# Two transformer layers: four-branch token mixer followed by routed mixture of experts

A Trainium2 kernel in Tile, and a series of changes to it. Each change is traced through the code, then its result is given.

For each of two layers, `mixer` computes four branches (stick-breaking attention, convolution, latent attention with rotary tables, and forget-gate attention) over 512 tokens, gates and sums them, projects, normalizes and computes router logits. Large products run on TensorE with operands split into a high and a low float32r part, accumulate in PSUM banks, and are evacuated by ScalarE and VectorE; weights stream through the `raw`, `wh` and `wl` rings of pool `wts`. `dispatch` sorts the 1024 token choices by expert into `xs` with one-hot matmuls. `experts` runs 32 blocks at register-held offsets, plus a runtime loop for experts with more than 128 choices, and stores to `ys_dram`, from which `combine` gathers two rows per token. Tile generates all semaphores from the accesses to each tile, and pools opened and closed on the left and right sides share the SBUF space.

## The inputs

The reference program's inputs, by name, type and shape:

~~~text
x: float32 [1, 512, 1024]
positions: int32 [1, 512]
w_in: float32 [2, 1024, 6564]
b_gate: float32 [2, 4096]
b_forget: float32 [2, 4]
mla_q_norm: float32 [2, 256]
mla_kv_norm: float32 [2, 128]
mla_w_uq: float32 [2, 256, 384]
mla_w_ukv: float32 [2, 128, 512]
conv_w: float32 [2, 31, 256]
conv_b: float32 [2, 256]
conv_ln_g: float32 [2, 256]
conv_ln_b: float32 [2, 256]
w_branch: float32 [2, 4, 256, 1024]
w_o: float32 [2, 1024, 1024]
ln1_g: float32 [2, 1024]
ln1_b: float32 [2, 1024]
w_router_group: float32 [2, 1024, 4]
b_router_group: float32 [2, 4]
w_router_expert: float32 [2, 1024, 32]
b_router_expert: float32 [2, 32]
w_exp_gate: float32 [2, 32, 1024, 256]
w_exp_up: float32 [2, 32, 1024, 256]
w_exp_down: float32 [2, 32, 256, 1024]
ln2_g: float32 [2, 1024]
ln2_b: float32 [2, 1024]
~~~

## The kernel

This version passes the check below.

~~~python
from contextlib import ExitStack
import numpy as np
import concourse.bass as bass
import concourse.tile as tile
from concourse import mybir
from concourse._compat import with_exitstack
F32 = mybir.dt.float32
F32R = mybir.dt.float32r
BF = mybir.dt.bfloat16
I32 = mybir.dt.int32
AF = mybir.ActivationFunctionType
OP = mybir.AluOpType
AX = mybir.AxisListType
ENG = mybir.EngineType
PSUM = bass.MemoryType.PSUM
DRAM = bass.MemoryType.DRAM
L = 2
S = 512
D = 1024
KD = D // 128
ALPHA = float((2.0 * L) ** 0.25)
EPS = 1e-5
NEG = -1e30
NE = 32
SLOTS = 1024
CAP = 128
BOUND = "offsets follow from counts of the router's choices, which add up to the number of slots"
C_ID, C_SUF, C_STRICT, C_STEP, C_CAUS, C_DIAG, C_PRE, C_MISC = 0, 128, 256, 384, 896, 1024, 1152, 1280
NC_COLS = C_MISC + 48
P_GB, P_CW, P_CB, P_CG, P_CBETA, P_QN, P_KN, P_RB = 0, 32, 94, 96, 98, 100, 102, 103
NP_COLS = 105
TWO_PI_HI = 6.28125
TWO_PI_MID = float(np.float32(2 * np.pi - 6.28125) // np.float32(2.0 ** -20) * 2.0 ** -20)
TWO_PI_LO = float(2 * np.pi - 6.28125 - TWO_PI_MID)
MAGIC = float(1.5 * 2 ** 23)
class Op:
    def __init__(self, f=None, h=None, l=None):
        self.f, self.h, self.l = f, h, l
    def __getitem__(self, ix):
        g = lambda a: None if a is None else a[ix]
        return Op(g(self.f), g(self.h), g(self.l))
def consts_array():
    c = np.zeros((128, NC_COLS), np.float32)
    i = np.arange(128)
    c[:, C_ID:C_ID + 128] = np.eye(128)
    c[:, C_SUF:C_SUF + 128] = -1.0 * (i[:, None] >= i[None, :])
    c[:, C_STRICT:C_STRICT + 128] = i[None, :] > i[:, None]
    c[:, C_STEP:C_STEP + 512] = i[:, None] <= np.arange(512)[None, :]
    c[:, C_CAUS:C_CAUS + 128] = NEG * (i[None, :] > i[:, None])
    c[:, C_DIAG:C_DIAG + 128] = NEG * (i[:, None] >= i[None, :])
    c[:, C_PRE:C_PRE + 128] = i[:, None] < i[None, :]
    inv = np.array([1.0, 0.5623413324356079, 0.3162277638912201, 0.17782793939113617, 0.10000000149011612,
                    0.05623413249850273, 0.03162277489900589, 0.017782794311642647, 0.009999999776482582,
                    0.005623413249850273, 0.003162277629598975, 0.0017782794311642647, 0.0010000000474974513,
                    0.000562341301701963, 0.0003162277571391314, 0.00017782794020604342], np.float32)
    c[:, C_MISC] = inv[i % 16]
    c[:, C_MISC + 1] = np.where(i % 32 < 16, -1.0, 1.0)
    c[:, C_MISC + 2] = EPS
    c[:, C_MISC + 3] = np.pi / 2
    c[:, C_MISC + 4:C_MISC + 12] = 8 - np.arange(8)
    c[:, C_MISC + 12:C_MISC + 16] = 4 - np.arange(4)
    c[:, C_MISC + 16:C_MISC + 48] = np.arange(32)
    return c
@with_exitstack
def mixer_moe_kernel(ctx: ExitStack, tc: tile.TileContext, a, out, dbg=None):
    nc = tc.nc
    PE, ACT, DVE, POOL, SP = nc.tensor, nc.scalar, nc.vector, nc.gpsimd, nc.sync
    consts = ctx.enter_context(tc.tile_pool(name="consts", bufs=1))
    wts = ctx.enter_context(tc.tile_pool(name="wts", bufs=1))
    small = ctx.enter_context(tc.tile_pool(name="small", bufs=2))
    ps = ctx.enter_context(tc.tile_pool(name="ps", bufs=2, space=PSUM))
    dram = ctx.enter_context(tc.tile_pool(name="dram", bufs=1, space=DRAM))
    RAW_BUFS = 4
    HL_BUFS = 4
    UB = 26
    def pool(name, side="left"):
        p = tc.tile_pool(name=name, bufs=1, side=side, reuse_waits="tile")
        return p, p.__enter__()
    def close(p):
        p.__exit__(None, None, None)
    def mm(o, x, y, start, stop):
        if x.h is not None and y.h is not None:
            PE.matmul(o, x.h, y.h, start=start, stop=False)
            PE.matmul(o, x.h, y.l, start=False, stop=False)
            PE.matmul(o, x.l, y.h, start=False, stop=stop)
        else:
            PE.matmul(o, x.f, y.f, start=start, stop=stop)
    def group(o, pairs):
        for i, (x, y) in enumerate(pairs):
            mm(o, x, y, i == 0, i == len(pairs) - 1)
    def split(h, l, src):
        ACT.activation(h, src, AF.Copy)
        DVE.tensor_tensor(l, src, h, op=OP.subtract)
    def pbank(tag, bufs):
        return ps.tile([128, 512], F32, name="ps_" + tag, tag=tag, bufs=bufs)
    def ps_mm():
        return pbank("mm", 3)
    def ps_s():
        return pbank("s", 2)
    def ps_t():
        return pbank("t", 2)
    def ps_y():
        return pbank("y", 1)
    def raw_tile():
        return wts.tile([128, 2048], F32, name="raw", tag="raw", bufs=RAW_BUFS)
    def load_raw(src, n=2048):
        r = raw_tile()
        SP.dma_start(r[:, :n], src)
        return r
    def split_chunk(src):
        n = src.shape[-1]
        h = wts.tile([128, 1024], F32R, name="wh", tag="wh", bufs=HL_BUFS)
        l = wts.tile([128, 1024], F32R, name="wl", tag="wl", bufs=HL_BUFS)
        split(h[:, :n], l[:, :n], src)
        return h[:, :n], l[:, :n]
    def split_group(raw, c):
        hs = []
        for q in range(2):
            h, l = split_chunk(raw[:, q * 4 * c:(q + 1) * 4 * c])
            hs.append((h.rearrange("p (k c) -> p k c", c=c), l.rearrange("p (k c) -> p k c", c=c)))
        return lambda k, c0, c1: Op(h=hs[k // 4][0][:, k % 4, c0:c1], l=hs[k // 4][1][:, k % 4, c0:c1])
    cst = consts.tile([128, NC_COLS], F32, name="cst")
    SP.dma_start(cst, a["consts"])
    ident = cst[:, C_ID:C_ID + 128]
    neg_suf = cst[:, C_SUF:C_SUF + 128]
    strict = cst[:, C_STRICT:C_STRICT + 128]
    step = cst[:, C_STEP:C_STEP + 512]
    eps_t = cst[:, C_MISC + 2:C_MISC + 3]
    bfc = consts.tile([128, 4, 128], BF, name="bfc")
    for j, c0 in enumerate((C_ID, C_CAUS, C_DIAG, C_PRE)):
        DVE.tensor_copy(bfc[:, j], cst[:, c0:c0 + 128])
    id_b, caus_b, diag_b, pre_b = (bfc[:, j] for j in range(4))
    ones_b = consts.tile([128, 128], BF, name="ones_b")
    DVE.memset(ones_b, 1.0)
    ones_n = consts.tile([128, 128], F32, name="ones_n")
    DVE.memset(ones_n, -1.0)
    ones_256 = consts.tile([128, 128], F32, name="ones_256")
    DVE.memset(ones_256, 1.0 / 256)
    ones_128 = consts.tile([128, 128], F32, name="ones_128")
    DVE.memset(ones_128, 1.0 / 128)
    x_dram = dram.tile([S, D], F32, name="x_dram")
    x1_dram = dram.tile([S, D], F32, name="x1_dram")
    ys_dram = dram.tile([SLOTS + CAP, D], F32, name="ys_dram")
    cos_t = consts.tile([128, S], F32, name="cos_t")
    sin_t = consts.tile([128, S], F32, name="sin_t")
    def rope_tables():
        with tc.tile_pool(name="rope", bufs=1) as rp:
            pi = rp.tile([128, S], I32, name="pi")
            SP.dma_start(pi, a["positions"].to_broadcast([128, S]))
            ang = rp.tile([128, S], F32, name="ang")
            DVE.tensor_copy(ang, pi)
            DVE.tensor_scalar(ang, ang, cst[:, C_MISC:C_MISC + 1], None, op0=OP.mult)
            def reduced(dst, quarter):
                n = rp.tile([128, S], F32, name="n")
                r = rp.tile([128, S], F32, name="r")
                DVE.tensor_scalar(n, ang, float(1 / (2 * np.pi)), quarter / 4.0, op0=OP.mult, op1=OP.add)
                DVE.tensor_scalar(n, n, MAGIC, None, op0=OP.add)
                DVE.tensor_scalar(n, n, -MAGIC, None, op0=OP.add)
                DVE.scalar_tensor_tensor(r, n, -TWO_PI_HI, ang, op0=OP.mult, op1=OP.add)
                DVE.scalar_tensor_tensor(r, n, -TWO_PI_MID, r, op0=OP.mult, op1=OP.add)
                DVE.scalar_tensor_tensor(r, n, -TWO_PI_LO, r, op0=OP.mult, op1=OP.add)
                if quarter:
                    DVE.tensor_scalar(r, r, float(np.pi / 2), None, op0=OP.add)
                DVE.tensor_scalar(r, r, float(np.pi), float(-np.pi), op0=OP.min, op1=OP.max)
                ACT.activation(dst, r, AF.Sin)
            reduced(cos_t, 1)
            reduced(sin_t, 0)
            DVE.tensor_scalar(sin_t, sin_t, cst[:, C_MISC + 1:C_MISC + 2], None, op0=OP.mult)
    rope_tables()
    def mixer(l, xpool, xh, xl):
        par = small.tile([128, NP_COLS], F32, name="par")
        SP.dma_start(par, a["params"][l])
        ypool, yp = pool("ypool")
        yh = yp.tile([128, 4, 2, S], F32R, name="yh")
        yl = yp.tile([128, 4, 2, S], F32R, name="yl")
        X = Op(h=xh, l=xl)
        att, ap = pool("att")
        def zgroup(g, evac):
            raw = load_raw(a["wz"][l, g])
            w = split_group(raw, 256)
            for c in range(2):
                p = ps_mm()
                group(p, [(w(k, c * 128, c * 128 + 128), X[:, k]) for k in range(KD)])
                evac(c, p)
        def tmp(name="u", n=S):
            return ap.tile([128, n], F32, name=name, tag="u" if n == S else name, bufs=UB if n == S else 2)
        qk_tile = tmp
        def v_put(v, t, p):
            if t % 2 == 0:
                v.append(tmp("v"))
            ACT.activation(v[t // 2][:, t % 2 * 256:t % 2 * 256 + 256], p[:, :256], AF.Copy)
        def v_get(v, t, h):
            return v[t // 2][:, t % 2 * 256 + h * 64:t % 2 * 256 + h * 64 + 64]
        def vgroup(src):
            v = []
            w = split_group(load_raw(src), 256)
            for t in range(4):
                p = ps_mm()
                group(p[:, :256], [(X[:, k, t * 128:(t + 1) * 128], w(k, 0, 256)) for k in range(KD)])
                v_put(v, t, p)
            return v
        def y_out(n, pr, p):
            split(yh[:, n, pr], yl[:, n, pr], p)
        def stick_breaking():
            v = vgroup(a["w_sbv"][l])
            q, k = [], []
            def ev_q(c, p):
                t = qk_tile()
                ACT.activation(t, p, AF.Copy, scale=0.125)
                q.append(t)
            def ev_k(c, p):
                t = qk_tile()
                DVE.tensor_copy(t, p)
                k.append(t)
            zgroup(0, ev_q)
            zgroup(1, ev_k)
            for pr in range(2):
                py = ps_y()
                for hh in range(2):
                    h = pr * 2 + hh
                    lo, hi = hh * 64, hh * 64 + 64
                    at = [None] * 4
                    acc = None
                    for kt in (3, 2, 1, 0):
                        n = S - kt * 128
                        pz = ps_s()
                        PE.matmul(pz[:, :n], k[pr][lo:hi, kt * 128:(kt + 1) * 128], q[pr][lo:hi, kt * 128:],
                                  start=True, stop=True)
                        e = tmp("sb_e")
                        ACT.activation(e[:, :n], pz[:, :n], AF.Abs)
                        ACT.activation(e[:, :n], e[:, :n], AF.Exp, scale=-1.0)
                        ACT.activation(e[:, :n], e[:, :n], AF.Ln, bias=1.0)
                        spl = tmp("sb_sp")
                        DVE.scalar_tensor_tensor(spl[:, :n], pz[:, :n], 0.0, e[:, :n], op0=OP.max, op1=OP.add)
                        DVE.tensor_tensor(spl[:, :128], spl[:, :128], strict, op=OP.mult)
                        PE.matmul(pz[:, :n], neg_suf, spl[:, :n], start=False, stop=False, skip_group_check=True)
                        if acc is not None:
                            PE.matmul(pz[:, 128:n], ones_n, acc[:, :n - 128], start=False, stop=False,
                                      skip_group_check=True)
                        PE.matmul(pz[:, :128], id_b, diag_b, start=False, stop=True, skip_group_check=True)
                        at[kt] = tmp("pt")
                        ACT.activation(at[kt][:, :n], pz[:, :n], AF.Exp)
                        if kt:
                            nacc = tmp("sb_acc")
                            if acc is None:
                                DVE.tensor_copy(nacc[:, :n], spl[:, :n])
                            else:
                                DVE.tensor_copy(nacc[:, :128], spl[:, :128])
                                DVE.tensor_tensor(nacc[:, 128:n], spl[:, 128:n], acc[:, :n - 128], op=OP.add)
                            acc = nacc
                    for kt in range(4):
                        PE.matmul(py[lo:hi, kt * 128:], v_get(v, kt, h), at[kt][:, :S - kt * 128],
                                  start=kt == 0, stop=kt == 3)
                y_out(1, pr, py)
        def softmax_attention(n, qh, kh, rows, scale, v):
            for pr in range(2):
                py = ps_y()
                for hh in range(2):
                    h = pr * 2 + hh
                    pq = []
                    for qt in range(4):
                        m = (qt + 1) * 128
                        p = ps_s()
                        PE.matmul(p[:, :m], qh[h][:rows, qt * 128:m], kh[h][:rows, :m], start=True, stop=False)
                        PE.matmul(p[:, m - 128:m], id_b, caus_b, start=False, stop=True)
                        mx = small.tile([128, 4], F32, name="mx", bufs=4)
                        DVE.tensor_reduce(mx[:, 0:1], p[:, :m], axis=AX.X, op=OP.max)
                        DVE.tensor_scalar(mx[:, 1:2], mx[:, 0:1], -scale, None, op0=OP.mult)
                        e = tmp("p")
                        ACT.activation(e[:, :m], p[:, :m], AF.Exp, scale=scale, bias=mx[:, 1:2],
                                       accum_out=mx[:, 2:3])
                        DVE.reciprocal(mx[:, 3:4], mx[:, 2:3])
                        DVE.tensor_scalar(e[:, :m], e[:, :m], mx[:, 3:4], None, op0=OP.mult)
                        pq.append(e)
                    lo, hi = hh * 64, hh * 64 + 64
                    for kt in range(4):
                        m = S - kt * 128
                        p = ps_t()
                        for qt in range(kt, 4):
                            PE.transpose(p[:, (qt - kt) * 128:(qt - kt + 1) * 128],
                                         pq[qt][:, kt * 128:(kt + 1) * 128], ident)
                        t = tmp("pt")
                        if kt % 2:
                            DVE.tensor_copy(t[:, :m], p[:, :m])
                        else:
                            ACT.activation(t[:, :m], p[:, :m], AF.Copy)
                        PE.matmul(py[lo:hi, kt * 128:], v_get(v, kt, h), t[:, :m],
                                  start=kt == 0, stop=kt == 3)
                y_out(n, pr, py)
        def rms(z, nt, ones, dst):
            p = ps_mm()
            for c in range(nt):
                sq = tmp("sq")
                ACT.activation(sq, z[c][0], AF.Square)
                PE.matmul(p, ones, sq, start=c == 0, stop=c == nt - 1)
            rs = tmp("rs")
            ACT.activation(rs, p, AF.Sqrt, bias=eps_t)
            DVE.reciprocal(rs, rs)
            for c in range(nt):
                DVE.scalar_tensor_tensor(dst[c], z[c][0], z[c][1], rs, op0=OP.mult, op1=OP.mult)
        def mla():
            zq, zk = [], []
            def ev(lst, col):
                def f(c, p):
                    t = qk_tile()
                    DVE.tensor_copy(t, p)
                    lst.append((t, par[:, col + c:col + c + 1]))
                return f
            zgroup(2, ev(zq, P_QN))
            raw = load_raw(a["w_ckv"][l], KD * 196)
            w = split_group(raw, 196)
            p = ps_mm()
            group(p, [(w(k, 0, 128), X[:, k]) for k in range(KD)])
            ev(zk, P_KN)(0, p)
            p = ps_mm()
            group(p[:68], [(w(k, 128, 196), X[:, k]) for k in range(KD)])
            ACT.activation(f[64:68], p[64:68], AF.Identity, bias=par[64:68, P_RB + 1:P_RB + 2])
            kr = tmp("kr")
            kr2 = tmp("kr2")
            DVE.tensor_tensor(kr[:32], p[:32], cos_t[:32], op=OP.mult)
            DVE.tensor_tensor(kr2[:32], p[32:64], sin_t[32:64], op=OP.mult)
            DVE.tensor_tensor(kr[:32], kr[:32], kr2[:32], op=OP.add)
            wu = load_raw(a["w_uqkv"][l], 1536)
            wk = wu[:, 1024:1536]
            qn = [z[0] for z in zq]
            rms(zq, 2, ones_256, qn)
            kn = [zk[0][0]]
            rms(zk, 1, ones_128, kn)
            v = []
            for t in range(4):
                p = ps_mm()
                PE.matmul(p[:, :256], kn[0][:, t * 128:(t + 1) * 128], wk[:, 256:512], start=True, stop=True)
                v_put(v, t, p)
            qh = [tmp("qh") for h in range(4)]
            kh = [tmp("kh") for h in range(4)]
            def qmm(c):
                p = ps_mm()
                for k in range(2):
                    PE.matmul(p, wu[:, k * 512 + c * 128:k * 512 + (c + 1) * 128], qn[k], start=k == 0, stop=k == 1)
                return p
            for c in range(2):
                p = qmm(c)
                ACT.activation(qh[2 * c][:64], p[:64], AF.Copy)
                ACT.activation(qh[2 * c + 1][:64], p[64:128], AF.Copy)
                p = ps_mm()
                PE.matmul(p, wk[:, c * 128:(c + 1) * 128], kn[0], start=True, stop=True)
                DVE.tensor_copy(kh[2 * c][:64], p[:64])
                DVE.tensor_copy(kh[2 * c + 1][:64], p[64:128])
            r1 = tmp("r1")
            r2 = tmp("r2")
            DVE.tensor_tensor(r1, qmm(2), cos_t, op=OP.mult)
            DVE.tensor_tensor(r2, qmm(3), sin_t, op=OP.mult)
            for h in range(4):
                DVE.tensor_tensor(qh[h][64:96], r1[32 * h:32 * h + 32], r2[32 * h:32 * h + 32], op=OP.add)
                ACT.activation(kh[h][64:96], kr[:32], AF.Copy)
            softmax_attention(0, qh, kh, 96, float(96 ** -0.5), v)
        def conv():
            s = [None, None]
            aa = [None, None]
            def ev_a(c, p):
                aa[c] = tmp("cv_a")
                ACT.activation(aa[c], p, AF.Copy)
            def ev_g(c, p):
                s[c] = tmp("cv_s")
                ACT.activation(s[c], p, AF.Sigmoid)
            zgroup(3, ev_a)
            zgroup(4, ev_g)
            acc = []
            for c in range(2):
                hp = tmp("cv_h", S + 30)
                DVE.memset(hp[:, :30], 0.0)
                DVE.tensor_tensor(hp[:, 30:], aa[c], s[c], op=OP.mult)
                t = tmp("cv_acc")
                DVE.tensor_scalar(t, hp[:, :S], par[:, P_CW + c * 31:P_CW + c * 31 + 1],
                                  par[:, P_CB + c:P_CB + c + 1], op0=OP.mult, op1=OP.add)
                for j in range(1, 31):
                    DVE.scalar_tensor_tensor(t, hp[:, j:j + S], par[:, P_CW + c * 31 + j:P_CW + c * 31 + j + 1], t,
                                             op0=OP.mult, op1=OP.add)
                acc.append(t)
            p = ps_mm()
            for c in range(2):
                PE.matmul(p, ones_256, acc[c], start=c == 0, stop=c == 1)
            for c in range(2):
                DVE.tensor_tensor(acc[c], acc[c], p, op=OP.subtract)
            p = ps_mm()
            for c in range(2):
                sq = tmp("sq")
                ACT.activation(sq, acc[c], AF.Square)
                PE.matmul(p, ones_256, sq, start=c == 0, stop=c == 1)
            rs = tmp("rs")
            ACT.activation(rs, p, AF.Sqrt, bias=eps_t)
            DVE.reciprocal(rs, rs)
            for c in range(2):
                DVE.tensor_tensor(acc[c], acc[c], rs, op=OP.mult)
                y = tmp("cv_y")
                ACT.activation(y, acc[c], AF.Silu, scale=par[:, P_CG + c:P_CG + c + 1],
                               bias=par[:, P_CBETA + c:P_CBETA + c + 1])
                split(yh[:, 2, c], yl[:, 2, c], y)
        def fox():
            v = vgroup(a["w_foxv"][l])
            qh = [tmp("qh") for h in range(4)]
            kh = [tmp("kh") for h in range(4)]
            def ev_q(c, p):
                ACT.activation(qh[2 * c][:64], p[:64], AF.Copy)
                ACT.activation(qh[2 * c + 1][:64], p[64:128], AF.Copy)
            def ev_k(c, p):
                DVE.tensor_copy(kh[2 * c][:64], p[:64])
                DVE.tensor_copy(kh[2 * c + 1][:64], p[64:128])
            zgroup(5, ev_q)
            zgroup(6, ev_k)
            e = tmp("fe")
            ACT.activation(e[64:68], f[64:68], AF.Abs)
            ACT.activation(e[64:68], e[64:68], AF.Exp, scale=-1.0)
            ACT.activation(e[64:68], e[64:68], AF.Ln, bias=1.0)
            DVE.scalar_tensor_tensor(f[64:68], f[64:68], 0.0, e[64:68], op0=OP.min, op1=OP.subtract)
            p = ps_t()
            for t in range(4):
                PE.transpose(p[:, t * 4:t * 4 + 4], f[64:68, t * 128:(t + 1) * 128], ident[64:68, 64:68])
            lf = tmp("lf")
            lf = lf.rearrange("p (t c) -> p t c", c=128)
            DVE.memset(lf, 0.0)
            DVE.tensor_copy(lf[:, :, 0:128:32], p[:, :16].rearrange("p (t c) -> p t c", c=4))
            p = ps_mm()
            for t in range(4):
                PE.matmul(p[:, t * 128:], lf[:, t], step[:, :S - t * 128], start=t == 0, stop=t == 3)
            for h in range(4):
                ACT.activation(kh[h][64:65], p[32 * h:32 * h + 1], AF.Copy, scale=-8.0)
                DVE.memset(qh[h][64:65], 1.0)
            softmax_attention(3, qh, kh, 65, 0.125, v)
        f = tmp("f")
        stick_breaking()
        conv()
        mla()
        fox()
        close(att)
        if dbg is not None and l == 0:
            SP.dma_start(dbg["yh"], yh.bitcast(F32))
        mpool, mp = pool("mpool", "right")
        mh = mp.tile([128, KD, S], F32R, name="mh")
        ml = mp.tile([128, KD, S], F32R, name="ml")
        with tc.tile_pool(name="gate", bufs=2, reuse_waits="tile") as gp:
            for j in range(KD):
                if j % 2 == 0:
                    wb = load_raw(a["w_branch"][l, j // 2])
                wbh, wbl = split_chunk(wb[:, j % 2 * 1024:j % 2 * 1024 + 1024])
                WB = Op(h=wbh.rearrange("p (c d) -> p c d", d=128), l=wbl.rearrange("p (c d) -> p c d", d=128))
                Y = Op(h=yh, l=yl)
                m = gp.tile([128, S], F32, name="m")
                for g in range(2):
                    raw = load_raw(a["wz"][l, 7 + 2 * j + g])
                    w = split_group(raw, 256)
                    for c in range(2):
                        n = 2 * g + c
                        p = ps_mm()
                        group(p, [(w(k, c * 128, c * 128 + 128), X[:, k]) for k in range(KD)])
                        sg = gp.tile([128, S], F32, name="sg", bufs=3)
                        ACT.activation(sg, p, AF.Sigmoid, bias=par[:, P_GB + 4 * j + n:P_GB + 4 * j + n + 1])
                        p2 = ps_s()
                        group(p2, [(WB[:, 2 * n + c2], Y[:, n, c2]) for c2 in range(2)])
                        if n == 0:
                            DVE.tensor_tensor(m, p2, sg, op=OP.mult)
                        else:
                            DVE.tensor_tensor(sg, p2, sg, op=OP.mult)
                            DVE.tensor_tensor(m, m, sg, op=OP.add)
                split(mh[:, j], ml[:, j], m)
        if dbg is not None and l == 0:
            SP.dma_start(dbg["mh"], mh.bitcast(F32))
        M = Op(h=mh, l=ml)
        close(ypool)
        close(xpool)
        hpool, hp_ = pool("hpool")
        rh = hp_.tile([128, 4, D], F32R, name="rh")
        rl = hp_.tile([128, 4, D], F32R, name="rl")
        lg = hp_.tile([128, 4, 36], F32, name="lg")
        rpool, rp = pool("rpool")
        r = [rp.tile([128, D], F32, name=f"r{t}") for t in range(4)]
        xsrc = a["x"] if l == 0 else x_dram
        for t in range(4):
            SP.dma_start(r[t], xsrc[t * 128:(t + 1) * 128])
        lng = rp.tile([128, D], F32, name="lng")
        lnb = rp.tile([128, D], F32, name="lnb")
        SP.dma_start(lng, a["ln1_g"][l:l + 1].to_broadcast([128, D]))
        SP.dma_start(lnb, a["ln1_b"][l:l + 1].to_broadcast([128, D]))
        for q in range(4):
            raw = load_raw(a["w_o"][l, q])
            w = split_group(raw, 256)
            for t in range(4):
                p = ps_mm()
                group(p[:, :256], [(M[:, k, t * 128:(t + 1) * 128], w(k, 0, 256)) for k in range(KD)])
                DVE.scalar_tensor_tensor(r[t][:, q * 256:(q + 1) * 256], r[t][:, q * 256:(q + 1) * 256], ALPHA,
                                         p[:, :256], op0=OP.mult, op1=OP.add)
        close(mpool)
        def layernorm(x, g, b):
            st = small.tile([128, 2, 6], F32, name="st", bufs=4)
            mv = small.tile([128, 4], F32, name="mv", bufs=4)
            for c in range(2):
                DVE.bn_stats(st[:, c], x[:, c * 512:(c + 1) * 512])
            DVE.bn_aggr(mv[:, 0:2], st)
            ACT.activation(mv[:, 2:3], mv[:, 1:2], AF.Sqrt, bias=eps_t)
            DVE.reciprocal(mv[:, 2:3], mv[:, 2:3])
            DVE.tensor_scalar(x, x, mv[:, 0:1], mv[:, 2:3], op0=OP.subtract, op1=OP.mult)
            DVE.tensor_tensor(x, x, g, op=OP.mult)
            DVE.tensor_tensor(x, x, b, op=OP.add)
        wr = rp.tile([128, KD, 36], F32, name="wr")
        SP.dma_start(wr, a["w_router"][l])
        lgT = rp.tile([36, S], F32, name="lgT")
        for t in range(4):
            layernorm(r[t], lng, lnb)
            SP.dma_start(x1_dram[t * 128:(t + 1) * 128], r[t])
            if dbg is not None and l == 0:
                SP.dma_start(dbg["x1"][t * 128:(t + 1) * 128], r[t])
            split(rh[:, t], rl[:, t], r[t])
            xt = rp.tile([128, KD, 128], F32, name="xt", bufs=2)
            for hf in range(2):
                p = ps_t()
                for k in range(4):
                    PE.transpose(p[:, k * 128:(k + 1) * 128], r[t][:, (hf * 4 + k) * 128:(hf * 4 + k + 1) * 128], ident)
                (ACT.copy if hf else DVE.tensor_copy)(xt[:, hf * 4:hf * 4 + 4], p.rearrange("p (k c) -> p k c", c=128))
            p = ps_mm()
            for k in range(KD):
                PE.matmul(p[:36, :128], wr[:, k], xt[:, k], start=k == 0, stop=k == KD - 1)
            ACT.activation(lgT[:, t * 128:(t + 1) * 128], p[:36, :128], AF.Identity, bias=par[:36, P_RB:P_RB + 1])
            p = ps_mm()
            PE.transpose(p[:, :36], lgT[:, t * 128:(t + 1) * 128], ident[:36, :36])
            DVE.tensor_copy(lg[:, t], p[:, :36])
        close(rpool)
        return hpool, rh, rl, lg
    def bc(x, shape):
        return x.to_broadcast(shape)
    def route(l, lg, rt):
        T = lambda name, shape, dt=F32: rt.tile([128] + list(shape), dt, name=name)
        rev8 = cst[:, C_MISC + 4:C_MISC + 12]
        rev4 = cst[:, C_MISC + 12:C_MISC + 16]
        io32 = cst[:, C_MISC + 16:C_MISC + 48]
        def first_max(e, rev, n, name):
            mx = T(name + "m", [4, 1])
            DVE.tensor_reduce(mx[:, :, 0], e, axis=AX.X, op=OP.max)
            eq = T(name + "q", [4, n])
            DVE.tensor_tensor(eq, e, bc(mx, [128, 4, n]), op=OP.is_ge)
            DVE.tensor_tensor(eq, eq, bc(rev[:, None, :], [128, 4, n]), op=OP.mult)
            mi = T(name + "i", [4, 1])
            DVE.tensor_reduce(mi[:, :, 0], eq, axis=AX.X, op=OP.max)
            DVE.tensor_tensor(eq, eq, bc(mi, [128, 4, n]), op=OP.is_equal)
            return mx, eq
        def softmax_exp(x, n, name):
            mx = T(name + "x", [4, 1])
            DVE.tensor_reduce(mx[:, :, 0], x, axis=AX.X, op=OP.max)
            e = T(name + "e", [4, n])
            DVE.tensor_tensor(e, x, bc(mx, [128, 4, n]), op=OP.subtract)
            ACT.activation(e, e, AF.Exp)
            return e
        ge = softmax_exp(lg[:, :, 0:4], 4, "g")
        gm, gsel = first_max(ge, rev4, 4, "gs")
        gsum = T("gsum", [4, 1])
        DVE.tensor_reduce(gsum[:, :, 0], ge, axis=AX.X, op=OP.add)
        prod = T("prod", [4, 4, 8])
        for t in range(4):
            DVE.tensor_tensor(prod[:, t], lg[:, t, 4:36].rearrange("p (g j) -> p g j", j=8),
                              bc(gsel[:, t, :, None], [128, 4, 8]), op=OP.mult)
        ig = T("ig", [4, 8])
        DVE.tensor_reduce(ig, prod.rearrange("p t g j -> p t j g"), axis=AX.X, op=OP.add)
        ee = softmax_exp(ig, 8, "e")
        m1, s1 = first_max(ee, rev8, 8, "t1")
        e2 = T("e2", [4, 8])
        DVE.scalar_tensor_tensor(e2, s1, -2.0, ee, op0=OP.mult, op1=OP.add)
        m2, s2 = first_max(e2, rev8, 8, "t2")
        den = T("den", [4, 1])
        DVE.tensor_tensor(den, m1, m2, op=OP.add)
        DVE.tensor_tensor(den, den, gsum, op=OP.mult)
        DVE.reciprocal(den, den)
        DVE.tensor_tensor(den, den, gm, op=OP.mult)
        w1 = small.tile([128, 4, 1], F32, name="w1")
        w2 = small.tile([128, 4, 1], F32, name="w2")
        DVE.tensor_tensor(w1, m1, den, op=OP.mult)
        DVE.tensor_tensor(w2, m2, den, op=OP.mult)
        o1 = T("o1", [4, 4, 8])
        o2 = T("o2", [4, 4, 8])
        for t in range(4):
            for o, s_ in ((o1, s1), (o2, s2)):
                DVE.tensor_tensor(o[:, t], bc(gsel[:, t, :, None], [128, 4, 8]), bc(s_[:, t, None, :], [128, 4, 8]),
                                  op=OP.mult)
        o1 = o1.rearrange("p t g j -> p t (g j)")
        o2 = o2.rearrange("p t g j -> p t (g j)")
        ob = T("ob", [4, NE], BF)
        DVE.tensor_tensor(ob, o1, o2, op=OP.add)
        pre = T("pre", [4, NE], BF)
        DVE.memset(pre[:, 0], 0.0)
        DVE.tensor_copy(pre[:, 1], ob[:, 0])
        for t in (2, 3):
            DVE.tensor_tensor(pre[:, t], pre[:, t - 1], ob[:, t - 1], op=OP.add)
        osum = T("osum", [NE])
        DVE.tensor_tensor(osum, pre[:, 3], ob[:, 3], op=OP.add)
        ones_f = T("ones_f", [1])
        DVE.memset(ones_f, 1.0)
        pc = ps_mm()
        PE.matmul(pc[:32, 0:1], osum, ones_f, start=True, stop=True)
        cn = T("cn", [4])
        DVE.tensor_copy(cn[:32, 0:1], pc[:32, 0:1])
        DVE.tensor_scalar(cn[:32, 1:2], cn[:32, 0:1], float(CAP), None, op0=OP.is_gt)
        DVE.tensor_scalar(cn[:32, 2:3], cn[:32, 0:1], float(2 * CAP), None, op0=OP.is_gt)
        DVE.tensor_tensor(cn[:32, 1:2], cn[:32, 1:2], cn[:32, 2:3], op=OP.add)
        DVE.tensor_scalar(cn[:32, 2:3], cn[:32, 0:1], float(3 * CAP), None, op0=OP.is_gt)
        DVE.tensor_tensor(cn[:32, 1:2], cn[:32, 1:2], cn[:32, 2:3], op=OP.add)
        cnb = T("cnb", [2, 128])
        DVE.tensor_copy(cnb[:32, 0], bc(cn[:32, 0:1], [32, 128]))
        DVE.tensor_copy(cnb[:32, 1], bc(cn[:32, 1:2], [32, 128]))
        ustri = cst[:32, C_PRE:C_PRE + 32]
        id32 = ident[:32, :32]
        pst = ps_mm()
        for q, (lh, rh) in enumerate(((cnb[:32, 0], ustri), (cnb[:32, 0], id32), (cnb[:32, 1], ustri),
                                      (cnb[:32, 1], id32))):
            PE.matmul(pst[:, q * 32:(q + 1) * 32], lh, rh, start=True, stop=True)
        tb = T("tb", [4, NE])
        DVE.tensor_copy(tb, pst[:, :128].rearrange("p (q e) -> p q e", e=NE))
        pr = ps_mm()
        prv = pr[:, :128].rearrange("p (t e) -> p t e", e=NE)
        PE.matmul(pr[:, :128], pre_b, ob.rearrange("p t e -> p (t e)"), start=True, stop=False)
        PE.matmul(pr[:, :128], ones_b, pre.rearrange("p t e -> p (t e)"), start=False, stop=True)
        sl = T("sl", [4, NE])
        DVE.tensor_tensor(sl, prv, bc(tb[:, 0:1, :], [128, 4, NE]), op=OP.add)
        slot = small.tile([128, 2, 4], F32, name="slot")
        for q, o in enumerate((o1, o2)):
            DVE.tensor_tensor(o, o, sl, op=OP.mult)
            DVE.tensor_reduce(slot[:, q], o, axis=AX.X, op=OP.add)
        sloti = small.tile([128, 2, 4], I32, name="sloti")
        DVE.tensor_copy(sloti, slot)
        regs = small.tile([1, 84], I32, name="regs")
        DVE.memset(regs, 0)
        DVE.tensor_copy(regs[:, 0:64], tb[0:1, 0:2].rearrange("p q e -> p (q e)"))
        lim = T("lim", [NE])
        DVE.tensor_tensor(lim[:1], tb[:1, 2], tb[:1, 3], op=OP.add)
        DVE.tensor_copy(regs[:, 64:65], lim[:1, 31:32])
        ja = T("ja", [8, NE])
        jb = T("jb", [8, NE])
        j8 = T("j8", [8, 1])
        DVE.tensor_scalar(j8[:, :, 0], rev8, -1.0, 8.0, op0=OP.mult, op1=OP.add)
        B3 = [1, 8, NE]
        DVE.tensor_tensor(ja[:1], bc(j8[:1], B3), bc(tb[:1, 2:3, :], B3), op=OP.subtract)
        DVE.tensor_tensor(jb[:1], bc(lim[:1, None, :], B3), bc(j8[:1], B3), op=OP.is_gt)
        sel = T("sel", [8, NE])
        DVE.tensor_scalar(sel[:1], ja[:1], 0.0, None, op0=OP.is_ge)
        DVE.tensor_tensor(sel[:1], sel[:1], jb[:1], op=OP.mult)
        DVE.tensor_scalar(ja[:1], ja[:1], -float(CAP), -float(CAP), op0=OP.mult, op1=OP.add)
        DVE.tensor_tensor(ja[:1], ja[:1], bc(tb[:1, 0:1, :], B3), op=OP.add)
        DVE.tensor_tensor(ja[:1], ja[:1], bc(tb[:1, 1:2, :], B3), op=OP.add)
        DVE.tensor_tensor(ja[:1], ja[:1], sel[:1], op=OP.mult)
        DVE.tensor_tensor(jb[:1], sel[:1], bc(io32[:1, None, :], B3), op=OP.mult)
        ov = T("ov", [2, 8])
        DVE.tensor_reduce(ov[:1, 0], ja[:1], axis=AX.X, op=OP.add)
        DVE.tensor_reduce(ov[:1, 1], jb[:1], axis=AX.X, op=OP.add)
        DVE.tensor_copy(regs[:, 66:82], ov[:1].rearrange("p a b -> p (a b)"))
        return w1, w2, slot, sloti, regs
    def dispatch(l, rh, rl, lg):
        spool, sp_ = pool("spool", "right")
        xs = sp_.tile([128, 2, KD, SLOTS + CAP], F32R, name="xs")
        with tc.tile_pool(name="route", bufs=1, reuse_waits="tile") as rt:
            w1, w2, slot, sloti, regs = route(l, lg, rt)
            if dbg is not None and l == 0:
                SP.dma_start(dbg["regs"], regs)
                SP.dma_start(dbg["sloti"], sloti)
            DVE.memset(xs[:, :, :, SLOTS:].bitcast(F32), 0.0)
            io = rt.tile([128, 512], F32, name="io")
            POOL.iota(io, pattern=[[1, 512]], base=0, channel_multiplier=0, allow_small_or_imprecise_dtypes=True)
            for hf in range(2):
                e = rt.tile([128, 4, 512], F32R, name="e", bufs=1)
                for t in range(4):
                    sh = rt.tile([128, 2], F32, name="sh", bufs=2)
                    DVE.tensor_scalar(sh, slot[:, :, t], float(-512 * hf), None, op0=OP.add)
                    e1 = rt.tile([128, 512], F32, name="e1", bufs=2)
                    DVE.tensor_scalar(e1, io, sh[:, 0:1], None, op0=OP.is_equal)
                    DVE.scalar_tensor_tensor(e[:, t], io, sh[:, 1:2], e1, op0=OP.is_equal, op1=OP.add)
                for k in range(KD):
                    p = ps_mm()
                    for t in range(4):
                        PE.matmul(p, rh[:, t, k * 128:(k + 1) * 128], e[:, t], start=t == 0, stop=False)
                        PE.matmul(p, rl[:, t, k * 128:(k + 1) * 128], e[:, t], start=False, stop=t == 3)
                    split(xs[:, 0, k, hf * 512:(hf + 1) * 512], xs[:, 1, k, hf * 512:(hf + 1) * 512], p)
        return spool, xs, w1, w2, sloti, regs
    def experts(l, xs, regs, xp):
        def block(load_gu, load_d, off_dve, off_sp, cnt):
            raws = [load_gu(0), load_gu(1), load_d()]
            xw = xp.tile([128, 2, KD, CAP], F32R, name="xw", tag="xw", bufs=2)
            DVE.tensor_copy(xw, xs[:, :, :, bass.ds(off_dve, CAP)])
            X = Op(h=xw[:, 0], l=xw[:, 1])
            p = ps_mm()
            i = 0
            for c in range(2):
                for q in range(2):
                    h, lo = split_chunk(raws[c][:, q * 1024:(q + 1) * 1024])
                    for kk in range(2):
                        k = c * 4 + q * 2 + kk
                        mm(p, X[:, k], Op(h=h[:, kk * 512:(kk + 1) * 512], l=lo[:, kk * 512:(kk + 1) * 512]),
                           k == 0, k == KD - 1)
            sg = xp.tile([128, 256], F32, name="sg", tag="sg", bufs=2)
            ACT.activation(sg, p[:, :256], AF.Silu)
            DVE.tensor_tensor(sg, sg, p[:, 256:512], op=OP.mult)
            pt = ps_t()
            for c in range(2):
                PE.transpose(pt[:, c * 128:(c + 1) * 128], sg[:, c * 128:(c + 1) * 128], ident)
            ht = xp.tile([128, 2, 128], F32, name="ht", tag="ht", bufs=2)
            ACT.activation(ht, pt[:, :256].rearrange("p (c n) -> p c n", n=128), AF.Copy)
            ob = xp.tile([128, D], F32, name="ob", tag="ob", bufs=2)
            for hf in range(2):
                p = ps_s()
                for c in range(2):
                    PE.matmul(p, ht[:, c], raws[2][:, c * 1024 + hf * 512:c * 1024 + (hf + 1) * 512],
                              start=c == 0, stop=c == 1)
                if hf:
                    DVE.tensor_copy(ob[:, 512:], p)
                else:
                    ACT.activation(ob[:, :512], p, AF.Copy)
            if cnt is None:
                SP.dma_start(ys_dram[bass.ds(off_sp, CAP)], ob)
            else:
                SP.dma_start(ys_dram[bass.ds(off_sp, 64)], ob[:64])
                SP.dma_start(ys_dram[bass.ds(off_sp + 64, 64)], ob[64:], cond=cnt > 64)
        def val(col, engines, hi):
            return nc.values_load(regs[0:1, col], engines=engines, min_val=0, max_val=hi,
                                  skip_runtime_bounds_check_because=BOUND)
        for e in range(NE):
            v = val(slice(e, e + 1), (ENG.DVE, ENG.SP), SLOTS)
            cnt = val(slice(32 + e, 33 + e), (ENG.SP,), SLOTS)
            block(lambda c, e=e: load_raw(a["w_gu"][l, e, :, c * 2048:(c + 1) * 2048]),
                  lambda e=e: load_raw(a["w_dn"][l, e]), v, v, cnt)
        nv = nc.values_load(regs[0:1, 64:65], min_val=0, max_val=7, skip_runtime_bounds_check_because=BOUND)
        with tc.For_i(0, nv, 1) as j:
            v = val(bass.ds(j + 66, 1), (ENG.DVE, ENG.SP), SLOTS)
            ev = val(bass.ds(j + 74, 1), (ENG.SP,), NE - 1)
            block(lambda c: load_raw(a["w_gu"][l][bass.ds(ev, 1), :, c * 2048:(c + 1) * 2048].rearrange("o p c -> p (o c)")),
                  lambda: load_raw(a["w_dn"][l][bass.ds(ev, 1)].rearrange("o p c -> p (o c)")), v, v, None)
    def combine(l, w1, w2, sloti, fin):
        cp = fin
        lng = cp.tile([128, D], F32, name="lng2")
        lnb = cp.tile([128, D], F32, name="lnb2")
        SP.dma_start(lng, a["ln2_g"][l:l + 1].to_broadcast([128, D]))
        SP.dma_start(lnb, a["ln2_b"][l:l + 1].to_broadcast([128, D]))
        for t in range(4):
            x1 = cp.tile([128, D], F32, name="x1", bufs=4)
            SP.dma_start(x1, x1_dram[t * 128:(t + 1) * 128])
            ACT.activation(x1, x1, AF.Copy, scale=ALPHA)
            for q, w in ((0, w1), (1, w2)):
                y = cp.tile([128, D], F32, name="y", bufs=4)
                POOL.indirect_dma_start(out=y, out_offset=None, in_=ys_dram[:SLOTS],
                                        in_offset=bass.IndirectOffsetOnAxis(ap=sloti[:, q, t:t + 1], axis=0),
                                        bounds_check=SLOTS - 1, oob_is_err=False)
                DVE.scalar_tensor_tensor(x1, y, w[:, t], x1, op0=OP.mult, op1=OP.add)
            st = small.tile([128, 2, 6], F32, name="st", bufs=4)
            mv = small.tile([128, 4], F32, name="mv", bufs=4)
            for c in range(2):
                DVE.bn_stats(st[:, c], x1[:, c * 512:(c + 1) * 512])
            DVE.bn_aggr(mv[:, 0:2], st)
            ACT.activation(mv[:, 2:3], mv[:, 1:2], AF.Sqrt, bias=eps_t)
            DVE.reciprocal(mv[:, 2:3], mv[:, 2:3])
            DVE.tensor_scalar(x1, x1, mv[:, 0:1], mv[:, 2:3], op0=OP.subtract, op1=OP.mult)
            DVE.tensor_tensor(x1, x1, lng, op=OP.mult)
            DVE.tensor_tensor(x1, x1, lnb, op=OP.add)
            yield t, x1
    def x_tiles():
        xpool, xp = pool("xpool")
        return xpool, xp.tile([128, KD, S], F32R, name="xh"), xp.tile([128, KD, S], F32R, name="xl")
    xpool, xh, xl = x_tiles()
    for q in range(2):
        raw = load_raw(a["xT"][:, q * 2048:(q + 1) * 2048])
        for c in range(2):
            k0 = q * 4 + c * 2
            split(xh[:, k0:k0 + 2], xl[:, k0:k0 + 2],
                  raw[:, c * 1024:(c + 1) * 1024].rearrange("p (k n) -> p k n", n=S))
    for l in range(L):
        hpool, rh, rl, lg = mixer(l, xpool, xh, xl)
        spool, xs, w1, w2, sloti, regs = dispatch(l, rh, rl, lg)
        close(hpool)
        epool, ep = pool("exp")
        experts(l, xs, regs, ep)
        close(epool)
        close(spool)
        last = l == L - 1
        if not last:
            xpool, xh, xl = x_tiles()
        fpool, fin = pool("fin", "right")
        for t, x2 in combine(l, w1, w2, sloti, fin):
            if last:
                SP.dma_start(out[t * 128:(t + 1) * 128], x2)
                continue
            SP.dma_start(x_dram[t * 128:(t + 1) * 128], x2)
            if dbg is not None:
                SP.dma_start(dbg["x2"][t * 128:(t + 1) * 128], x2)
            for hf in range(2):
                p = ps_t()
                for k in range(4):
                    PE.transpose(p[:, k * 128:(k + 1) * 128],
                                 x2[:, (hf * 4 + k) * 128:(hf * 4 + k + 1) * 128], ident)
                split(xh[:, hf * 4:hf * 4 + 4, t * 128:(t + 1) * 128],
                      xl[:, hf * 4:hf * 4 + 4, t * 128:(t + 1) * 128], p.rearrange("p (k c) -> p k c", c=128))
        close(fpool)
def layout(inp):
    g = {k: np.asarray(v) for k, v in inp.items()}
    c = np.ascontiguousarray
    w = g["w_in"].reshape(L, KD, 128, -1).transpose(0, 2, 1, 3)
    cols = lambda lo, hi: c(w[..., lo:hi]).reshape(L, 128, -1)
    gates = w[..., 2468:].reshape(L, 128, KD, 4, KD, 128)
    gates = gates.transpose(0, 4, 1, 2, 3, 5).reshape(L, KD, 128, KD, 2, 256).transpose(0, 1, 4, 2, 3, 5)
    gates = gates.reshape(L, 16, 128, KD * 256)
    head = np.stack([cols(416, 672), cols(672, 928), cols(0, 256), cols(1184, 1440), cols(1440, 1696),
                     cols(1696, 1952), cols(1952, 2208)], axis=1)
    uq = g["mla_w_uq"].reshape(L, 2, 128, 4, 96).transpose(0, 2, 1, 3, 4)
    uq_r = uq[..., 64:]
    uq_s = np.concatenate([uq_r[..., 16:], uq_r[..., :16]], axis=-1)
    w_uq = np.concatenate([uq[..., :64].reshape(L, 128, 2, 256), uq_r.reshape(L, 128, 2, 128),
                           uq_s.reshape(L, 128, 2, 128)], axis=-1)
    ukv = g["mla_w_ukv"].reshape(L, 128, 4, 128)
    col = lambda v, n: v.reshape(L, n, 128).transpose(0, 2, 1)
    params = np.zeros((L, 128, NP_COLS), np.float32)
    params[:, :, P_GB:P_GB + 32] = g["b_gate"].reshape(L, 4, KD, 128).transpose(0, 3, 2, 1).reshape(L, 128, 32)
    params[:, :, P_CW:P_CW + 62] = g["conv_w"].reshape(L, 31, 2, 128).transpose(0, 3, 2, 1).reshape(L, 128, 62)
    params[:, :, P_CB:P_CB + 2] = col(g["conv_b"], 2)
    params[:, :, P_CG:P_CG + 2] = col(g["conv_ln_g"], 2)
    params[:, :, P_CBETA:P_CBETA + 2] = col(g["conv_ln_b"], 2)
    params[:, :, P_QN:P_QN + 2] = col(g["mla_q_norm"], 2)
    params[:, :, P_KN:P_KN + 1] = col(g["mla_kv_norm"], 1)
    params[:, :4, P_RB] = g["b_router_group"]
    params[:, 4:36, P_RB] = g["b_router_expert"]
    params[:, 64:68, P_RB + 1] = g["b_forget"]
    wr = np.concatenate([g["w_router_group"], g["w_router_expert"]], axis=-1)
    kp = lambda v: v.reshape(L, NE, KD, 128, 256).transpose(0, 1, 3, 2, 4)
    return {
        "x": c(g["x"][0]),
        "xT": c(g["x"][0].T.reshape(KD, 128, S).transpose(1, 0, 2)).reshape(128, KD * S),
        "positions": c(g["positions"]),
        "consts": consts_array(),
        "params": params,
        "wz": c(np.concatenate([head, gates], axis=1)),
        "w_ckv": c(np.concatenate([w[..., 256:416], w[..., 400:416], w[..., 384:400], w[..., 2464:2468]], axis=-1)).reshape(L, 128, -1),
        "w_sbv": cols(928, 1184),
        "w_foxv": cols(2208, 2464),
        "w_uqkv": c(np.concatenate([w_uq.reshape(L, 128, 1024), ukv[..., :64].reshape(L, 128, 256),
                                    ukv[..., 64:].reshape(L, 128, 256)], axis=-1)),
        "w_branch": c(g["w_branch"].reshape(L, 4, 2, 128, KD, 128).transpose(0, 4, 3, 1, 2, 5).reshape(L, 4, 2, 128, 1024).transpose(0, 1, 3, 2, 4)).reshape(L, 4, 128, 2048),
        "w_o": c(g["w_o"].reshape(L, KD, 128, 4, 256).transpose(0, 3, 2, 1, 4)).reshape(L, 4, 128, KD * 256),
        "ln1_g": c(g["ln1_g"]), "ln1_b": c(g["ln1_b"]), "ln2_g": c(g["ln2_g"]), "ln2_b": c(g["ln2_b"]),
        "w_router": c(wr.reshape(L, KD, 128, 36).transpose(0, 2, 1, 3)),
        "w_gu": c(np.concatenate([kp(g["w_exp_gate"]), kp(g["w_exp_up"])], axis=-1)).reshape(L, NE, 128, KD * 512),
        "w_dn": c(g["w_exp_down"].reshape(L, NE, 2, 128, D).transpose(0, 1, 3, 2, 4)).reshape(L, NE, 128, 2 * D),
    }
def kernel(**inputs):
    import concourse.bacc as _bacc
    from concourse.bass_utils import run_bass_kernel_spmd as _run
    nc = _bacc.Bacc("TRN2", target_bir_lowering=False, num_devices=1)
    arrays, aps = {}, {}
    for name, v in layout(inputs).items():
        arrays[f"in_{name}_dram"] = v
        aps[name] = nc.dram_tensor(f"in_{name}_dram", v.shape, mybir.dt.from_np(v.dtype), kind="ExternalInput").ap()
    out = nc.dram_tensor("out_0_dram", (S, D), F32, kind="ExternalOutput").ap()
    with tile.TileContext(nc) as tc:
        mixer_moe_kernel(tc, aps, out)
    r = _run(nc, [arrays], core_ids=[0])
    return r.results[0]["out_0_dram"].reshape(1, S, D)
~~~

## The check

Each version is built for the chip and then run in the instruction-level simulator with its race detector on. The run must end, and the outputs must be finite and agree with the reference within bounds. A version can fail by a data race (a PSUM bank conflict among them), a semaphore race, a deadlock, NaN or inf, wrong values, a read of memory that it has not written, or a refusal by the build. The simulator fills memory that was never written with NaN and refuses most reads of bytes that still belong to an earlier tile. Tile gives a tile its slot at its first write; tiles of one tag take their slots in the order in which the code first writes them, while other ready work may be reordered; a deadlock over slots is found when the kernel is built.

## Change 1, to the kernel above

~~~diff
--- before.py
+++ after.py
@@ -70,9 +70,9 @@
     small = ctx.enter_context(tc.tile_pool(name="small", bufs=2))
     ps = ctx.enter_context(tc.tile_pool(name="ps", bufs=2, space=PSUM))
     dram = ctx.enter_context(tc.tile_pool(name="dram", bufs=1, space=DRAM))
-    RAW_BUFS = 4
-    HL_BUFS = 4
-    UB = 26
+    RAW_BUFS = 5
+    HL_BUFS = 5
+    UB = 22
     def pool(name, side="left"):
         p = tc.tile_pool(name=name, bufs=1, side=side, reuse_waits="tile")
         return p, p.__enter__()
@@ -225,7 +225,7 @@
                         n = S - kt * 128
                         pz = ps_s()
                         PE.matmul(pz[:, :n], k[pr][lo:hi, kt * 128:(kt + 1) * 128], q[pr][lo:hi, kt * 128:],
-                                  start=True, stop=True)
+                                  start=True, stop=False)
                         e = tmp("sb_e")
                         ACT.activation(e[:, :n], pz[:, :n], AF.Abs)
                         ACT.activation(e[:, :n], e[:, :n], AF.Exp, scale=-1.0)
@@ -287,15 +287,25 @@
                         PE.matmul(py[lo:hi, kt * 128:], v_get(v, kt, h), t[:, :m],
                                   start=kt == 0, stop=kt == 3)
                 y_out(n, pr, py)
+        def rstd(p):
+            v = tmp("var")
+            DVE.tensor_scalar(v, p, EPS, None, op0=OP.add)
+            rs = tmp("rs")
+            ACT.activation(rs, v, AF.Sqrt)
+            DVE.reciprocal(rs, rs)
+            t = tmp("nt")
+            DVE.tensor_tensor(t, rs, rs, op=OP.mult)
+            DVE.tensor_tensor(t, t, v, op=OP.mult)
+            DVE.tensor_scalar(t, t, -0.5, 1.5, op0=OP.mult, op1=OP.add)
+            DVE.tensor_tensor(rs, rs, t, op=OP.mult)
+            return rs
         def rms(z, nt, ones, dst):
             p = ps_mm()
             for c in range(nt):
                 sq = tmp("sq")
                 ACT.activation(sq, z[c][0], AF.Square)
                 PE.matmul(p, ones, sq, start=c == 0, stop=c == nt - 1)
-            rs = tmp("rs")
-            ACT.activation(rs, p, AF.Sqrt, bias=eps_t)
-            DVE.reciprocal(rs, rs)
+            rs = rstd(p)
             for c in range(nt):
                 DVE.scalar_tensor_tensor(dst[c], z[c][0], z[c][1], rs, op0=OP.mult, op1=OP.mult)
         def mla():
@@ -387,9 +397,7 @@
                 sq = tmp("sq")
                 ACT.activation(sq, acc[c], AF.Square)
                 PE.matmul(p, ones_256, sq, start=c == 0, stop=c == 1)
-            rs = tmp("rs")
-            ACT.activation(rs, p, AF.Sqrt, bias=eps_t)
-            DVE.reciprocal(rs, rs)
+            rs = rstd(p)
             for c in range(2):
                 DVE.tensor_tensor(acc[c], acc[c], rs, op=OP.mult)
                 y = tmp("cv_y")
@@ -435,6 +443,7 @@
         close(att)
         if dbg is not None and l == 0:
             SP.dma_start(dbg["yh"], yh.bitcast(F32))
+            SP.dma_start(dbg["yl"], yl.bitcast(F32))
         mpool, mp = pool("mpool", "right")
         mh = mp.tile([128, KD, S], F32R, name="mh")
         ml = mp.tile([128, KD, S], F32R, name="ml")
@@ -465,6 +474,7 @@
                 split(mh[:, j], ml[:, j], m)
         if dbg is not None and l == 0:
             SP.dma_start(dbg["mh"], mh.bitcast(F32))
+            SP.dma_start(dbg["ml"], ml.bitcast(F32))
         M = Op(h=mh, l=ml)
         close(ypool)
         close(xpool)
~~~

The change enlarges the `raw` and `wh`/`wl` rings, shrinks tag `u` to 22 slots, leaves the first `pz` matmul's group open, moves normalization into `rstd` with a Newton step, and adds debug dumps. Two things are to be checked: whether the larger `wts` rings fit in SBUF beside `xs`, `hpool` and `route` in `dispatch`, and whether 22 slots cover the `u` tiles alive together in each branch.

Five `raw` tiles of 8 KiB and five each of `wh` and `wl` at 4 KiB take 80 KiB per partition. `consts` adds about 12 KiB, `small` 2.3, `hpool` 32.6 (`rh` and `rl` 16 each, plus `lg`), and `xs` 2 × 8 × 1152 × 4 bytes = 72. That makes about 199 KiB. The Trainium skill ("SBUF — State Buffer") gives about 208 usable KiB, which leaves about 9. Pool `route` asks for 8 KiB for `e`, 4 for two `e1`, 2 for `io` and about 8.5 for the tiles made by `T`. It needs 22.5 and cannot be placed.

Tag `u` is fullest in `mla`: `f`, `kr`, two `zq`, one `zk`, two `v`, four `qh`, four `kh`, `r1` and `r2` are 17 tiles, so 22 slots suffice.

With `stop=False`, the `AF.Abs` activation reads `pz` inside an open group, a second fault. Pool sizes follow from shapes and `bufs` alone, while an open group shows only when instructions are followed in order, so `route` is met first.

Verdict: the build refuses it.

Result: the version was refused by the build.

~~~text
ValueError: Not enough space for pool "route" with 22.53125 kb per partition, max_allocated=0 in MemoryType.SB. There was 9.03125 kb per partition left
  Pool allocated at kernel.py:666
  line 864, in kernel: mixer_moe_kernel(tc, aps, out)
~~~

## Change 2, to the kernel above

~~~diff
--- before.py
+++ after.py
@@ -287,15 +287,25 @@
                         PE.matmul(py[lo:hi, kt * 128:], v_get(v, kt, h), t[:, :m],
                                   start=kt == 0, stop=kt == 3)
                 y_out(n, pr, py)
+        def rstd(p):
+            v = tmp("var")
+            DVE.tensor_scalar(v, p, EPS, None, op0=OP.add)
+            rs = tmp("rs")
+            ACT.activation(rs, v, AF.Sqrt)
+            DVE.reciprocal(rs, rs)
+            t = tmp("nt")
+            DVE.tensor_tensor(t, rs, rs, op=OP.mult)
+            DVE.tensor_tensor(t, t, v, op=OP.mult)
+            DVE.tensor_scalar(t, t, -0.5, 1.5, op0=OP.mult, op1=OP.add)
+            DVE.tensor_tensor(rs, rs, t, op=OP.mult)
+            return rs
         def rms(z, nt, ones, dst):
             p = ps_mm()
             for c in range(nt):
                 sq = tmp("sq")
                 ACT.activation(sq, z[c][0], AF.Square)
                 PE.matmul(p, ones, sq, start=c == 0, stop=c == nt - 1)
-            rs = tmp("rs")
-            ACT.activation(rs, p, AF.Sqrt, bias=eps_t)
-            DVE.reciprocal(rs, rs)
+            rs = rstd(p)
             for c in range(nt):
                 DVE.scalar_tensor_tensor(dst[c], z[c][0], z[c][1], rs, op0=OP.mult, op1=OP.mult)
         def mla():
@@ -387,9 +397,7 @@
                 sq = tmp("sq")
                 ACT.activation(sq, acc[c], AF.Square)
                 PE.matmul(p, ones_256, sq, start=c == 0, stop=c == 1)
-            rs = tmp("rs")
-            ACT.activation(rs, p, AF.Sqrt, bias=eps_t)
-            DVE.reciprocal(rs, rs)
+            rs = rstd(p)
             for c in range(2):
                 DVE.tensor_tensor(acc[c], acc[c], rs, op=OP.mult)
                 y = tmp("cv_y")
@@ -435,6 +443,7 @@
         close(att)
         if dbg is not None and l == 0:
             SP.dma_start(dbg["yh"], yh.bitcast(F32))
+            SP.dma_start(dbg["yl"], yl.bitcast(F32))
         mpool, mp = pool("mpool", "right")
         mh = mp.tile([128, KD, S], F32R, name="mh")
         ml = mp.tile([128, KD, S], F32R, name="ml")
~~~

The change computes the reciprocal standard deviation for `rms` and `conv` in a new helper, `rstd`, which adds a Newton step and two temporaries, and adds a debug dump of `yl`. Two things are to be checked: whether `rstd` returns the inverse square root of `p` plus `EPS` within bounds, and whether the 26 slots of tag `u` admit `var`, `rs` and `nt` beside the tiles still alive.

`rstd` writes `v` as `p` plus `EPS` on VectorE, with `p` its only PSUM input. `rs` becomes the Sqrt of `v` on ScalarE and then its reciprocal on VectorE. The next lines form `t` = 1.5 − 0.5·`rs`²·`v` and multiply `rs` by it, which is the Newton step for the inverse square root. A relative error d in the first `rs` becomes about 1.5·d². Each tile is fully written before it is read, so `rstd` returns 1/sqrt(`p` + `EPS`) up to rounding.

`var`, `rs` and `nt` have 512 columns, so each takes one of the 26 slots of tag `u`, and pool `att` does not grow. In `conv`, two `acc` tiles stand beside them: five. In `rms`, two `zq`, one `zk`, `f` and `kr` stand beside them: eight. `var` and `nt` have their last readers inside `rstd`, so they are free before `mla` reaches its peak of 17 tiles with `v`, `qh`, `kh`, `r1` and `r2`. No tile waits for a slot that cannot come back.

Verdict: it passes the check.

Result: the version passed the check.

## Change 3, on top of change 2

~~~diff
--- before.py
+++ after.py
@@ -474,6 +474,7 @@
                 split(mh[:, j], ml[:, j], m)
         if dbg is not None and l == 0:
             SP.dma_start(dbg["mh"], mh.bitcast(F32))
+            SP.dma_start(dbg["ml"], ml.bitcast(F32))
         M = Op(h=mh, l=ml)
         close(ypool)
         close(xpool)
@@ -634,7 +635,6 @@
         sloti = small.tile([128, 2, 4], I32, name="sloti")
         DVE.tensor_copy(sloti, slot)
         regs = small.tile([1, 84], I32, name="regs")
-        DVE.memset(regs, 0)
         DVE.tensor_copy(regs[:, 0:64], tb[0:1, 0:2].rearrange("p q e -> p (q e)"))
         lim = T("lim", [NE])
         DVE.tensor_tensor(lim[:1], tb[:1, 2], tb[:1, 3], op=OP.add)
~~~

The change removes the `DVE.memset` that zeroed `regs` in `route` and adds a debug dump of `ml`. Two things are to be checked: whether every column of `regs` that `values_load` or the `dbg["regs"]` transfer reads is written by one of the remaining copies, and whether the runtime-indexed reads at `j + 66` and `j + 74` stay inside the columns filled from `ov`.

`regs` keeps three writers: the copy of `tb` into columns 0 to 63, the copy of `lim[:1, 31:32]` into 64, and the copy of `ov` into 66 to 81. Columns 65, 82 and 83 now have none. The unrolled loads read `slice(e, e + 1)` and `slice(32 + e, 33 + e)`, which are 0 to 63, and `regs[0:1, 64:65]` gives `nv`. The transfer to `dbg["regs"]` would read the whole row, but `kernel` calls `mixer_moe_kernel(tc, aps, out)` with `dbg` left at None, so it is never issued. Every column read at a fixed index has a writer, and Tile orders the load after it.

`nv` counts the blocks beyond each expert's first 128 choices. An expert with b such blocks holds at least 128·b + 1 of the 1024 choices, so the blocks number at most 7 and `j` runs to 6. `j + 66` then reaches 72 and `j + 74` reaches 80. Two `tensor_reduce` calls fill all 16 values of `ov`, so both reads fall on written columns.

Verdict: it passes the check.

Result: the version passed the check.
